# Hybrid layer: gated FFN, LRU and S5 mixer, second gated FFN

A Trainium2 kernel in Tile, and a series of changes to it. Each change is traced through the code, then its result is given.

The kernel works on features by tokens: eight 128-row feature tiles, each in two token halves of 512. Matrix operands are split into a rounded hi part and a remainder lo, and the large products use a seven-product 2×2 block scheme whose moving-operand sums are prepared once and kept in the `act` slots. Matmuls accumulate in eight PSUM banks, the Vector and Scalar engines evacuate and gate them, and intermediates travel through DRAM tiles. `Plan` records every call, derives its dependences from overlapping accesses, and puts the calls into one order in which a call starts only when its predecessors are done and its tiles have slots. `issue` emits the calls in that order, and the framework adds the semaphores.

## The inputs

The reference program's inputs, by name, type and shape:

~~~text
x: float32 [1, 1024, 1024]
c: float32 [1, 1024]
mod_w: float32 [1, 1024, 9216]
mod_b: float32 [1, 9216]
norm1_g: float32 [1, 1024]
ffn1_w_up: float32 [1, 1024, 5632]
ffn1_w_down: float32 [1, 2816, 1024]
norm2_g: float32 [1, 1024]
w_in: float32 [1, 1024, 4608]
b_in: float32 [1, 4608]
conv_w: float32 [1, 4, 1024]
conv_b: float32 [1, 1024]
lru_w_r: float32 [1, 16, 64, 64]
lru_b_r: float32 [1, 1024]
lru_w_i: float32 [1, 16, 64, 64]
lru_b_i: float32 [1, 1024]
lru_lambda: float32 [1, 1024]
proj_a: float32 [1, 1024, 1024]
s5_a_re: float32 [1, 32, 64]
s5_a_im: float32 [1, 32, 64]
s5_log_dt: float32 [1, 32]
s5_b_re: float32 [1, 32, 64, 16]
s5_b_im: float32 [1, 32, 64, 16]
s5_c_re: float32 [1, 32, 16, 64]
s5_c_im: float32 [1, 32, 16, 64]
s5_d: float32 [1, 512]
glu_w: float32 [1, 512, 512]
glu_b: float32 [1, 512]
proj_b: float32 [1, 512, 1024]
w_out: float32 [1, 1024, 1024]
norm3_g: float32 [1, 1024]
ffn2_w_up: float32 [1, 1024, 5632]
ffn2_w_down: float32 [1, 2816, 1024]
final_g: float32 [1024]
~~~

## The kernel

This version passes the check below. Parts that the changes do not touch are left out, as marked.

~~~python
from bisect import bisect_left
from contextlib import ExitStack, contextmanager
from heapq import heappop, heappush
import concourse.bass as bass
import concourse.tile as tile
from concourse import mybir
from concourse._compat import with_exitstack
from concourse.masks import make_identity
F32 = mybir.dt.float32
F32R = mybir.dt.float32r
BF16 = mybir.dt.bfloat16
AF = mybir.ActivationFunctionType
ALU = mybir.AluOpType
P = 128
D = 1024
ND = D // P
S = 1024
H = 512
FF = 2816
NF = FF // P
EPS = 1e-6
WEIGHTS_AHEAD = 200
SIDE_AHEAD = 140
SUMS_AHEAD = 300
GATED_AHEAD = 100
SAME_TABLE = 100
LAST = 2
M_OUT = 2
W_ALONE, W_PAIRED = 2, 6
PROJ_A = ((0, 4), (1, 5), (2, 6), (3, 7))
OUT_POOL = ((), (0, 1, 2, 3, 4, 5, 6, 7), (1, 4, 7))
LED2 = 2
S5_RATE, LRU_RATE = 0.7, 1.0
GLU_AFTER = 6
IN_ORDER = tuple(
    (k, int(n)) for k, n in (v.split() for v in (
        "xa 0", "mgb 0", "xa 1", "xa 2", "mgb 1", "xa 3", "xa 4", "mgb 2", "xa 5", "xa 6",
        "mgb 3", "xa 7", "mgb 4", "mgb 5", "mgb 6", "mgb 7",
    ))
)
SETUP_RATE, MOD_RATE, GAIN_RATE, LATE_RATE = 1.0, 0.14, 0.1, 0.16
TAGS = {
    "act": (65, 512), "tmp": (6, 512), "sd": (1, 512), "wr": (4, 1024), "wh": (8, 512), "wl": (8, 512),
    "mw": (1, 1024), "re": (2, 512), "cb": (1, 128), "ps": (8, 512),
}
PARTS = (
    ((6, True), (6, False), (6, True), (4, False)),
    ((6, True), (6, True), (6, True), (4, False)),
)
COLS = {}
_n = 0
for _name, _w in (
    ("norm1_g", 8), ("norm2_g", 8), ("norm3_g", 8), ("final_g", 8), ("mod_b", 72),
    ("b_in", 36), ("conv_w", 32), ("conv_b", 8), ("lru_b_r", 8), ("lru_b_i", 8),
    ("lru_lambda", 8), ("glu_b", 4), ("s5_d", 16), ("s5_a_re", 16), ("s5_a_im", 16),
    ("s5_log_dt", 16),
):
    COLS[_name] = (_n, _w)
    _n += _w
NCOLS = _n
class Plan:
    ENGINES = {"vector": "DVE", "scalar": "ACT", "gpsimd": "POOL", "tensor": "PE", "sync": "SP"}
    LATENCY = {
        "vector": (127, 130), "scalar": (143, 130), "gpsimd": (102, 190), "tensor": (0, 120),
    }
    FLEXIBLE = ("vector", "scalar", "gpsimd")
    LANDING = 1800
    SUM_ISSUE = 1000.0
    EXTRA = {"vector": 0.0, "scalar": 0.0, "gpsimd": 600.0}
    TABLES = {
        AF.Silu: "silu", AF.Sigmoid: "sigmoid", AF.Exp: "exp", AF.Tanh: "exp",
        AF.Sqrt: "sqrt", AF.Gelu_apprx_tanh: "gelu",
    }
    class Engine:
        def __init__(self, plan, name):
            self.plan, self.name = plan, name
        def __getattr__(self, method):
            return lambda *a, **k: self.plan.record(self.name, method, a, k)
# ... lines 79 to 88 left out
    def group(self):
        self.open = []
        yield
        calls, self.open = self.open, None
        if calls:
            self.add(calls)
    @contextmanager
    def ahead(self, n):
        self.early += n
        yield
        self.early -= n
    def record(self, engine, method, args, kwargs):
        call = (engine, method, args, kwargs)
        if self.open is None:
            self.add([call])
        else:
            self.open.append(call)
    def either(self, *calls):
        self.other[len(self.ops)] = {c[0]: [c] for c in calls}
        self.add([calls[0]])
    def two(self, op, out, a, b):
        self.vector.tensor_tensor(out, a, b, op)
    def plus(self, out, src):
        self.gpsimd.dma_start(out, src, accum_op=ALU.add)
    def rounded(self, out, src):
        self.scalar.activation(out, src, AF.Copy)
# ... lines 115 to 135 left out
        def hit(a, b):
            return a[0] < b[1] and b[0] < a[1] and a[2] < b[3] and b[2] < a[3]
        def inside(a, b):
            return b[0] <= a[0] and a[1] <= b[1] and b[2] <= a[2] and a[3] <= b[3]
# ... lines 140 to 181 left out
    def switches(self, n, table):
        _, method, args, _ = self.ops[n][0][0]
        return method == "activation" and self.TABLES.get(args[2], table) != table
# ... lines 185 to 191 left out
        def wide(a):
            return hasattr(a, "tensor") and a.space != bass.MemoryType.PSUM and (
                a.shape[1:] == args[0].shape[1:] or a.shape[-1] > 1
            )
# ... lines 196 to 200 left out
    def order(self):
# ... lines 202 to 219 left out
        for n in range(n_ops):
            if not waits[n]:
                heappush(ready[engine[n]], (ops[n][3], n))
        busy = {e: False for e in self.ENGINES}
# ... lines 224 to 227 left out
        def fits(n):
            want = {}
            for t in needs[n]:
                want[self.tag[t]] = want.get(self.tag[t], 0) + 1
            return all(
                len(free[g]) - k >= bisect_left(queue[g], n) for g, k in want.items()
            )
# ... lines 235 to 247 left out
        while done < n_ops:
# ... lines 249 to 332 left out
            while events and events[0][0] <= now:
# ... lines 334 to 344 left out
                for u in users[n]:
                    if (engine[u] == engine[n] and not dma) != (kind == 1):
                        continue
                    waits[u] -= 1
                    if not waits[u]:
                        heappush(ready[engine[u]], (ops[u][3], u))
        self.length = now
        return order
    def calls(self, n):
        return self.other[n][self.chosen[n]] if n in self.chosen else self.ops[n][0]
    def place(self, a):
        if not (hasattr(a, "offset") and hasattr(a, "tensor") and a.tensor.name in self.tiles):
            return a
        return bass.AP(self.tiles[a.tensor.name].bitcast(a.dtype).tensor, a.offset, a.ap)
    def issue(self, tc):
        with tc.manual_schedule():
            for n in self.order():
                calls, names = self.calls(n), self.ops[n][2]
                for t in names:
                    if self.first[t] == n:
                        home = self.home[t]
                        tag, shape, dt = self.tag[t], *self.shape[t]
                        self.tiles[t] = self.pools[tag].tile(
# ... lines 368 to 373 left out
class Layer:
    def __init__(self, ctx, tc, io):
# ... lines 376 to 378 left out
        self.const = ctx.enter_context(tc.tile_pool(name="const", bufs=1))
        self.sp = ctx.enter_context(tc.tile_pool(name="act", bufs=1))
        self.pp = ctx.enter_context(
            tc.tile_pool(name="psum", bufs=1, space=bass.MemoryType.PSUM)
# ... lines 383 to 387 left out
        self.dp = ctx.enter_context(tc.tile_pool(name="dram", bufs=1, space=bass.MemoryType.DRAM))
    def spread(self, job, rate):
        self.jobs.append([job, rate, 0.0])
    def tick(self):
        for j in list(self.jobs):
            j[2] += j[1]
            while j[2] >= 1.0 - 1e-9:
                j[2] -= 1.0
                if next(j[0], self) is self:
                    self.jobs.remove(j)
                    break
    def finish_jobs(self):
        for job, _, _ in self.jobs:
            for _ in job:
                pass
        self.jobs = []
    def name(self, s):
        self.uid += 1
        return f"{s}_{self.uid}"
    def new(self, tag, n=None, dt=F32):
        shape = [P, n or TAGS[tag][1]]
        t = self.nc.pools[tag].tile(shape, dt, tag=f"{tag}0", name=self.name(tag))
        self.nc.tag[t.name], self.nc.shape[t.name] = tag, (shape, dt)
        return t
    def act(self, dt=F32):
        return self.new("act", dt=dt)
    def tmp(self, dt=F32, n=H):
        return self.new("tmp", n, dt)
    def bank(self):
        return self.new("ps")
    def split_pair(self, src, n=H):
        t = self.new("mw", dt=F32R)
        self.nc.scalar.activation(t[:, :n], src, AF.Copy)
        self.nc.vector.tensor_sub(t[:, n : 2 * n], src, t.bitcast(F32)[:, :n])
        return t.bitcast(F32)[:, : 2 * n]
    def con(self, s, shape, dt=F32):
        return self.const.tile(shape, dt, tag=s, name=s)
    def col(self, name, i, n=1):
        a, _ = COLS[name]
        return self.cols[:, a + i : a + i + n]
    def weight(self, src, n=1024):
        with self.nc.ahead(WEIGHTS_AHEAD):
            raw = self.new("wr")
            self.nc.sync.dma_start(raw[:, :n], src)
            return [self.split_weight(raw[:, c : min(c + 512, n)]) for c in range(0, n, 512)]
    def split_weight(self, raw):
        n = raw.shape[1]
        hi = self.new("wh", dt=F32R)[:, :n]
        lo = self.new("wl", dt=F32R)[:, :n]
        self.nc.rounded(hi, raw)
        self.nc.two(ALU.subtract, lo, raw, hi.bitcast(F32))
        return hi, lo
    def side_weight(self, src, n):
        with self.nc.ahead(SIDE_AHEAD):
            raw = self.act()[:, :n]
            self.nc.sync.dma_start(raw, src)
            hi, lo = self.act(F32R)[:, :n], self.act(F32R)[:, :n]
            self.nc.rounded(hi, raw)
            self.nc.two(ALU.subtract, lo, raw, hi.bitcast(F32))
            return [(hi, lo)]
    def mm(self, ps, w, x, first, last, onto=False):
        self.nc.tensor.matmul(ps, lhsT=w, rhs=x, start=first, stop=last, skip_group_check=onto)
    def products(self, banks, w, c, xs, first, last, onto=False):
        hi, lo = w[c // 512]
        cols = slice(c % 512, c % 512 + P)
        with self.nc.group():
# ... lines 454 to 456 left out
            for ps, x in zip(banks, xs):
                self.mm(ps, lo[:, cols], x[0], False, last, onto)
    def split(self, src, into=None):
        hi, lo = into or (self.act(F32R), self.act(F32R))
        self.nc.rounded(hi, src)
        self.nc.two(ALU.subtract, lo, src, hi.bitcast(F32))
        return hi, lo
    def pair_weights(self, srcs):
        nc = self.nc
        n = srcs[0].shape[1] // 2
        with nc.ahead(WEIGHTS_AHEAD):
            a, b = self.new("wr"), self.new("wr")
            s1 = self.new("re")[:, :n]
            nc.sync.dma_start(b[:, : 2 * n], srcs[1])
            nc.sync.dma_start(a[:, : 2 * n], srcs[0])
            a1, a2, b1, b2 = a[:, :n], a[:, n : 2 * n], b[:, :n], b[:, n : 2 * n]
            nc.scalar.activation(s1, b1, AF.Copy)
            nc.scalar.activation(b1, b1, AF.Copy, scale=-1.0)
            nc.plus(b1, srcs[0][:, :n])
            nc.plus(s1, srcs[1][:, n : 2 * n])
            w = {1: self.split_weight(a1)}
            nc.scalar.activation(a1, b2, AF.Copy, scale=-1.0)
            nc.plus(a1, b1)
            w[2] = self.split_weight(a2)
            nc.plus(a2, a1)
            w[6] = self.split_weight(a1)
            w[7] = self.split_weight(b1)
            w[5] = self.split_weight(s1)
            w[4] = self.split_weight(b2)
            w[3] = self.split_weight(a2)
            return {k: [v] for k, v in w.items()}
    def pair_operands(self, b11, b21, b12, b22, known):
        nc = self.nc
        xs = {k: [] for k in range(1, 8)}
        xs.update(known)
        for i, (p, q, r, s) in enumerate(zip(b11, b21, b12, b22)):
            t1, t2 = self.act(), self.act()
            nc.two(ALU.subtract, t1, r, p)
            nc.two(ALU.subtract, t2, t1, s)
            nc.two(ALU.subtract, r, s, r)
            for k, t in ((1, p), (2, q), (3, s)):
                if k not in known:
                    xs[k].append(self.split(t))
            t4 = self.tmp() if i == len(b11) - 1 else q
            nc.two(ALU.add, t4, t2, q)
            for k, t in ((6, t2), (7, r), (5, t1), (4, t4)):
                xs[k].append(self.split(t))
        return xs
    def pair_operands_by_product(self, b11, b21, b12, b22):
        nc = self.nc
        split = lambda ts: [self.split(t) for t in ts]
        xs = {1: split(b11)}
        t1 = [self.act() for _ in b11]
        for t, r, p in zip(t1, b12, b11):
            nc.two(ALU.subtract, t, r, p)
        t2 = [self.act() for _ in b11]
        for t, a, v in zip(t2, t1, b22):
            nc.two(ALU.subtract, t, a, v)
        xs[6] = split(t2)
        xs[2] = split(b21)
        for r, v in zip(b12, b22):
            nc.two(ALU.subtract, r, v, r)
        xs[7] = split(b12)
        xs[5] = split(t1)
        for q, t in zip(b21, t2):
            nc.two(ALU.add, q, t, q)
        xs[4] = split(b21)
        xs[3] = split(b22)
        return xs
    def pair(self, w, xs):
        nc = self.nc
        def product(ps, k, onto=False):
            n = len(xs[k])
            for i in range(n):
                self.products([ps], w[k], i * P, [xs[k][i]], not onto and i == 0, i == n - 1, onto)
        a, b, c, d = (self.bank() for _ in range(4))
        s1, u2, s5 = self.tmp(), self.tmp(), self.tmp()
        product(a, 1)
        with nc.ahead(SUMS_AHEAD):
            nc.scalar.activation(s1, a, AF.Copy)
        self.tick()
        product(b, 6)
        with nc.ahead(SUMS_AHEAD):
            nc.vector.tensor_add(u2, b, s1)
        self.tick()
        product(a, 2, True)
        self.tick()
        product(b, 7, True)
        with nc.ahead(SUMS_AHEAD):
            nc.vector.tensor_add(s1, b, s1)
        self.tick()
        product(c, 5)
        with nc.ahead(SUMS_AHEAD):
            nc.vector.tensor_add(s5, c, s1)
        self.tick()
        product(d, 4)
        with nc.ahead(SUMS_AHEAD):
            nc.vector.tensor_add(s1, s1, d)
        self.tick()
        product(c, 3, True)
        with nc.ahead(SUMS_AHEAD):
            nc.vector.tensor_add(u2, c, u2)
        self.tick()
        return a, u2, s1, s5
    def modulation(self, i, d, tag="mw"):
        nc = self.nc
        raw = self.new(tag)
        nc.sync.dma_start(raw, self.io["mod_w"][i * 8 + d])
        m = self.mods[:, i * 8 + d : i * 8 + d + 1]
        nc.vector.scalar_tensor_tensor(
# ... lines 567 to 577 left out
    def mod(self, i, d):
        return self.mods[:, i * 8 + d : i * 8 + d + 1]
    def square(self, st, x, d, rows=False):
# ... lines 581 to 588 left out
        if rows or d < ND - 1:
            acc = self.act()[:, :n]
            nc.two(ALU.add, acc, st[0], sq)
            st[0] = acc
        if rows:
            return
        if d == ND - 2:
            hi, lo = self.tmp(F32R)[:, :n], self.tmp(F32R)[:, :n]
            nc.scalar.activation(hi, acc, AF.Copy)
            nc.vector.tensor_sub(lo, acc, hi.bitcast(F32))
            st[1] = self.bank()
            for b in range(n // P):
                c = slice(b * P, (b + 1) * P)
                out = st[1][:, 2 * b : 2 * b + 2]
                self.mm(out, hi[:, c], self.ones, b == 0, False, b > 0)
                self.mm(out, lo[:, c], self.ones, False, True, b > 0)
        if d == ND - 1:
            for b in range(n // P):
                self.mm(
                    st[1][:, 2 * b : 2 * b + 2], sq[:, b * P : (b + 1) * P],
                    self.ones.bitcast(F32), False, True, True,
                )
    def root(self, out, sums):
        self.nc.scalar.activation(out, sums, AF.Sqrt, bias=self.eps, scale=1.0 / D)
    def rstd_rows(self, st):
        nc = self.nc
        hi, lo = self.tmp(F32R), self.tmp(F32R)
        nc.scalar.activation(hi, st[0], AF.Copy)
        nc.vector.tensor_sub(lo, st[0], hi.bitcast(F32))
        ps = self.bank()
        self.mm(ps, self.ones_p, hi, True, False)
        self.mm(ps, self.ones_p, lo, False, True)
        root = self.tmp()
        self.root(root, ps)
        r = self.act()
        nc.vector.reciprocal(r, root)
        return r
    def rstd(self, ps, n):
# ... lines 627 to 632 left out
        for b in range(k):
            self.mm(
                out[:, b * P : (b + 1) * P], r[:, 2 * b : 2 * b + 1].to_broadcast([P, P]),
                self.ident, True, True,
            )
        return out
    def modulate(self, x, r, l, d):
        nc = self.nc
        if r is not None:
            nc.vector.tensor_mul(x, x, r)
        hi, lo = self.act(F32R), self.act(F32R)
        nc.scalar.activation(
            x, x, AF.Identity, bias=self.mod(3 * l, d),
            scale=self.gsc[:, l * 8 + d : l * 8 + d + 1],
        )
        nc.rounded(hi, x)
        nc.two(ALU.subtract, lo, x, hi.bitcast(F32))
        return hi, lo
    def gate(self, f, h, a, b, pa):
        nc = self.nc
        s = self.tmp() if pa else a
        nc.scalar.activation(s, a, AF.Silu)
        nc.vector.tensor_mul(s, s, b)
        nc.sync.dma_start(self.g_d[f][:, h * H : (h + 1) * H], s)
    def lead(self, srcs, u, done):
        ws = [self.weight(src) for src in srcs]
        banks = [self.bank() for _ in ws]
        for k in range(ND):
            for w, b in zip(ws, banks):
                self.products([b], w, k * P, [u[0][k]], k == 0, k == ND - 1)
            self.tick()
        for i, b in enumerate(banks):
            done(0, i, b)
        for i, w in enumerate(ws):
            b = self.bank()
            for k in range(ND):
                self.products([b], w, k * P, [u[1][k]], k == 0, k == ND - 1)
                if k % 4 == 3:
                    self.tick()
            done(1, i, b)
    def up_first(self, w_up, u):
        held = {}
        def done(h, i, b):
            if i % 2 == 0:
                held[h, i] = b
            else:
                self.gate(i // 2, h, held[h, i - 1], b, True)
        self.lead([w_up[i] for i in range(2 * LED2)], u, done)
    def tile_of(self, w, k_tiles, xs, c0=0, stride=P):
        b = [self.bank(), self.bank()]
        for k in range(k_tiles):
            c = c0 + k * stride
            self.products(b, w, c, [xs[0][k], xs[1][k]], k == 0, k == k_tiles - 1)
            if k % 2:
                self.tick()
        return b
    def up(self, w_up, u, t, f0, job=None):
        xs = self.pair_operands(
            t[0][:4], t[0][4:], t[1][:4], t[1][4:], {1: u[0][:4], 2: u[0][4:], 3: u[1][4:]}
        )
        for f in range(f0, NF):
            c11, c12, c21, c22 = self.pair(self.pair_weights([w_up[2 * f], w_up[2 * f + 1]]), xs)
            self.gate(f, 0, c11, c21, True)
            self.gate(f, 1, c12, c22, False)
            if job and f == f0:
                job()
    def gated(self, k, h):
        t = self.act()
        self.nc.sync.dma_start(t, self.g_d[k][:, h * H : (h + 1) * H])
        return t
    def down(self, w_down, src, xd, gain, on_x, pieces, parts):
        nc = self.nc
        x = [[None] * ND, [None] * ND]
        def tokens(h):
            return slice(h * H, (h + 1) * H)
        def load(at, d, h):
            x[h][d] = self.act()
            nc.sync.dma_start(x[h][d], at[d][:, tokens(h)])
        def finish(d, h, c, first):
            if xd is None:
                if first:
                    load(src, d, h)
                t = x[h][d]
                nc.vector.scalar_tensor_tensor(t, c, self.mod(gain, d), t, ALU.mult, ALU.add)
                return
            z = c if c.space != bass.MemoryType.PSUM else self.tmp()
            nc.scalar.activation(z, c, AF.Copy, scale=self.mod(gain, d))
            nc.plus(xd[d][:, tokens(h)], z)
        f0 = 0
        for n, paired in parts:
# ... lines 723 to 763 left out
class Small:
    MAGIC = 12582912.0
    def __init__(self, L, t, n):
        self.nc = L.nc
        self.free = [t[:, k : k + n] for k in range(0, t.shape[1], n)]
    def new(self):
        return self.free.pop(0)
    def drop(self, *vs):
        self.free.extend(vs)
    def tt(self, a, b, op, out=None):
        out = self.new() if out is None else out
        self.nc.vector.tensor_tensor(out, a, b, op)
        return out
    def mul(self, a, b, out=None):
        return self.tt(a, b, ALU.mult, out)
    def add(self, a, b, out=None):
        return self.tt(a, b, ALU.add, out)
    def sub(self, a, b, out=None):
        return self.tt(a, b, ALU.subtract, out)
    def ts(self, a, s0, op0, s1=None, op1=None, out=None):
        out = self.new() if out is None else out
        if op1 is None:
            self.nc.vector.tensor_scalar(out, a, s0, None, op0)
        else:
            self.nc.vector.tensor_scalar(out, a, s0, s1, op0, op1)
        return out
    def stt(self, a, s, b, op0, op1, out=None):
        out = self.new() if out is None else out
        self.nc.vector.scalar_tensor_tensor(out, a, s, b, op0, op1)
        return out
    def round(self, a, scale):
        n = self.ts(a, scale, ALU.mult, self.MAGIC, ALU.add)
        return self.ts(n, self.MAGIC, ALU.subtract, out=n)
    def series(self, cs, x):
        q = self.ts(x, cs[0], ALU.mult)
        for c in cs[1:]:
            self.stt(q, c, x, ALU.add, ALU.mult, out=q)
        return q
# ... lines 802 to 840 left out
    def cmul(self, a, b, out=None):
        re, im = out if out is not None else (self.new(), self.new())
        t, v = self.mul(a[0], b[0]), self.mul(a[1], b[1])
        w, y = self.mul(a[0], b[1]), self.mul(a[1], b[0])
        self.sub(t, v, out=re)
        self.add(w, y, out=im)
        self.drop(t, v, w, y)
        return re, im
# ... lines 849 to 857 left out
def wide(v, *shape):
    return v.to_broadcast([v.shape[0], *shape])
def s5_setup(L):
    nc = L.nc
    L.stv_d = L.dp.tile([8, P, 1024], F32, name="stv_d")
    L.sty_d = L.dp.tile([8, P, 1536], F32, name="sty_d")
    L.e_d = L.dp.tile([8, P, 1024], F32, name="e_d")
# ... lines 865 to 939 left out
        def wq(x):
            return wide(x.rearrange("p (q o) -> p q o", o=1), 16, 16)
# ... lines 942 to 953 left out
        def pwr(c):
            return wide(tab[:, t, c, q : q + 2].rearrange("p q (j o) -> p q j o", o=1), 2, 4, 16)
        def val(c):
            return wide(src[:, c, q : q + 2].rearrange("p q (o h) -> p q o h", o=1), 2, 4, 16)
# ... lines 958 to 982 left out
            nc.vector.tensor_copy(cv[r, 0, :, g], st["c"][r, 0, q : q + 2])
            nc.vector.tensor_scalar(
                cv[r, 1, :, g], st["c"][r, 1, q : q + 2], -1.0, None, ALU.mult
            )
        st[n] = z, y, cb
    def products(n):
        q = 2 * n
        z, y, cb = st.pop(n)
        ps = L.bank()
        for k in range(4):
            c = slice(k * P, k * P + P)
            nc.tensor.transpose(ps[:, c], z[:, c], L.ident)
        nc.scalar.dma_start(L.stv_d[n], L.split_pair(ps))
        yield
        ps = L.bank()
        for p in range(2):
            for c in range(2):
                L.mm(
                    ps[:, p * 32 : p * 32 + 32],
                    z[:, (c * 2 + p) * P : (c * 2 + p + 1) * P],
                    cb[:, (c * 2 + p) * 32 : (c * 2 + p + 1) * 32],
                    c == 0, c == 1,
                )
        t = L.new("sd")[:, :256]
        nc.gpsimd.memset(t, 0.0)
        tv = t.rearrange("p (q c) -> p q c", q=2)
        yield
        kv = ps[:, :64].rearrange("p (q c) -> p q c", q=2)
        nc.vector.tensor_copy(tv[:, :, 96:128], kv)
        for j in range(3):
            for i in range(j + 1):
                k = 32 * (3 - j + i)
                nc.vector.tensor_copy(
                    tv[32 * i : 32 * i + 32, :, 32 * j : 32 * j + 32], kv[k : k + 32]
                )
        for p in range(2):
            nc.vector.scalar_tensor_tensor(
                tv[:, p], L.ident, L.col("s5_d", q + p), tv[:, p], ALU.mult, ALU.add
            )
        nc.scalar.dma_start(L.sty_d[n][:, :1024], L.split_pair(y))
        yield
        nc.scalar.dma_start(L.sty_d[n][:, 1024:], L.split_pair(t, 256))
    def phases(n):
        q = 2 * n
        low, high = st["tabs"]
        e = L.new("mw")
        for o, (i, j), op in ((0, (0, 1), ALU.subtract), (1, (1, 0), ALU.add)):
            h, t = e[:, o * H : (o + 1) * H], L.new("sd")
            for out, k, c in ((h, 0, i), (t, 1, j)):
                nc.vector.tensor_mul(
                    out.rearrange("p (q a b) -> p q a b", q=2, a=16),
                    wide(low[:, k, q : q + 2].rearrange("p q (o b) -> p q o b", o=1), 2, 16, 16),
                    wide(high[:, c, q : q + 2].rearrange("p q (a o) -> p q a o", o=1), 2, 16, 16),
                )
            nc.two(op, h, h, t)
            yield
        nc.scalar.dma_start(L.e_d[n], e)
    yield from params()
    for n in range(8):
        yield
        yield from unit(n)
        yield
        yield from phases(n)
        yield from products(n)
def softplus_scales(L):
    v = Small(L, L.new("sd"), 8)
    lam = L.col("lru_lambda", 0, 8)
    neg = v.ts(lam, -1.0, ALU.mult)
    mx = v.tt(lam, neg, ALU.max)
# ... lines 1052 to 1064 left out
class Mixer:
    def __init__(self, L, u, t, x1_d):
        self.L, self.nc, self.u, self.t, self.x1_d = L, L.nc, u, t, x1_d
        dp = L.dp
        self.xb_d = dp.tile([4, P, 4, 256], F32, name="xb_d")
        self.y_d = dp.tile([4, P, 4, 256], F32, name="y_d")
        self.ya_d = dp.tile([8, P, S], F32, name="ya_d")
        self.ga_d = dp.tile([8, P, S], F32, name="ga_d")
        self.mga_d = dp.tile([8, P, S], F32, name="mga_d")
        self.mgb_d = dp.tile([8, P, S], F32, name="mgb_d")
        self.m_d = dp.tile([8, P, S], F32, name="m_d")
        self.q_d = dp.tile([8, P, S], F32, name="q_d")
        self.u_d = dp.tile([8, P, H], F32, name="u_d")
        self.lru = {}
        self.s5 = {}
    def w_in(self, i):
        return self.L.weight(self.L.io["w_in"][i])
    def put_xb(self, m, h, ps):
        L, nc = self.L, self.nc
        t = L.tmp()
        nc.scalar.activation(
            t.rearrange("p (j c) -> p c j", j=4), ps.rearrange("p (c j) -> p c j", j=4),
            AF.Identity, bias=L.col("b_in", 16 + m),
        )
        nc.scalar.dma_start(
            self.xb_d[m][:, :, h * 128 : (h + 1) * 128], t.rearrange("p (j c) -> p j c", j=4)
        )
    def s5_load(self, n):
        L, nc = self.L, self.nc
        m, q = n // 2, (n % 2) * 2
        xs = L.act()
        for j in range(4):
            nc.sync.dma_start(
                xs[32 * j : 32 * j + 32].rearrange("p (q c) -> p q c", q=2),
                self.xb_d[m].rearrange("(q h) j c -> j h q c", q=4)[j, :, q : q + 2],
            )
        x = L.split(xs)
        w = [(self.constant(L.stv_d[n], 0), self.constant(L.stv_d[n], 1))]
        e = L.new("mw")
        nc.sync.dma_start(e, L.e_d[n])
        self.s5[n] = x, w, e[:, :512], e[:, 512:]
    def s5_units(self):
        self.s5_load(0)
        for n in range(8):
            yield
            yield from self.s5_state(n)
            if n < 7:
                self.s5_load(n + 1)
            yield
            self.s5_out(n)
    def constant(self, src, k):
        t = self.L.act(F32R)
        self.nc.sync.dma_start(t.bitcast(F32), src[:, k * 512 : k * 512 + 512])
        return t
    def s5_state(self, n):
# ... lines 1120 to 1122 left out
        for c in range(2):
            b = L.bank()
            for p in range(2):
                cs = slice(p * 256, p * 256 + 256)
                k = (c * 2 + p) * P
                L.products([b[:, cs]], w, k, [(x[0][:, cs], x[1][:, cs])], True, True)
            vs.append(b)
        gs = []
# ... lines 1131 to 1144 left out
        for (a, b), op in (((0, 1), ALU.subtract), ((1, 0), ALU.add)):
            f, t = L.tmp(), L.tmp()
            nc.two(ALU.mult, f, gs[a], er)
            nc.two(ALU.mult, t, gs[b], ei)
            o = L.tmp()
            ov = o.rearrange("p (q c) -> p q c", q=2)
# ... lines 1151 to 1153 left out
            nc.vector.tensor_tensor(ov[:, :, 1:], fv[:, :, :255], tv[:, :, :255], op)
            hs.append(L.split(o))
            yield
        wy = [(self.constant(L.sty_d[n], 0), self.constant(L.sty_d[n], 1))]
        wt = self.constant(L.sty_d[n], 2)
        self.s5[n] = x, hs, wy, [(wt[:, :256], wt[:, 256:])]
    def s5_out(self, n):
# ... lines 1161 to 1163 left out
        b = L.bank()
        for p in range(2):
            cs = slice(p * 256, p * 256 + 256)
            for i, (w, k, v) in enumerate((
                (wt, p * P, x), (wy, p * P, hs[0]), (wy, (2 + p) * P, hs[1]),
            )):
                L.products(
                    [b[:, cs]], w, k, [(v[0][:, cs], v[1][:, cs])], i == 0, i == 2
                )
        y = L.tmp()
        nc.scalar.activation(y, b, AF.Gelu_apprx_tanh)
        for j in range(4):
            nc.scalar.dma_start(
                self.y_d[m].rearrange("(q h) j c -> j h q c", q=4)[j, :, q : q + 2],
                y[32 * j : 32 * j + 32].rearrange("p (q c) -> p q c", q=2),
            )
    def glu(self):
        L, nc = self.L, self.nc
        ys, sp = [], [[], []]
        for k in range(4):
            t = [L.act(), L.act()]
            for g in range(2):
                nc.sync.dma_start(
                    t[g].rearrange("p (j c) -> p j c", j=2), self.y_d[k][:, 2 * g : 2 * g + 2]
                )
                sp[g].append(L.split(t[g]))
            ys.append(t)
        for n in range(4):
            b = L.tile_of(L.weight(L.io["glu_w"][n], 512), 4, sp)
            for g in range(2):
                s = L.tmp()
                nc.scalar.activation(s, b[g], AF.Sigmoid, bias=L.col("glu_b", n))
                nc.two(ALU.mult, ys[n][g], ys[n][g], s)
        out = [[], []]
        for h in range(2):
            for n in range(4):
                hi, lo = L.act(F32R), L.act(F32R)
                hv = hi.rearrange("p (c j) -> p j c", j=4)
                lv = lo.rearrange("p (c j) -> p j c", j=4)
                hb = hi.bitcast(F32).rearrange("p (c j) -> p j c", j=4)
                for g in range(2):
# ... lines 1205 to 1207 left out
                    nc.vector.tensor_sub(lv[:, js], src, hb[:, js])
                out[h].append((hi, lo))
        return out
    def conv(self, n, ps):
        L, nc = self.L, self.nc
        xa, xc = [], []
        for h in range(2):
            t = L.tmp()
# ... lines 1216 to 1263 left out
    def scan(self, n):
# ... lines 1265 to 1268 left out
        for h in range(2):
            nc.two(ALU.mult, ix[h], ix[h], w[h])
            nc.vector.tensor_tensor_scan(
                w[h], a[h], ix[h], 0.0 if h == 0 else w[0][:, H - 1 : H], ALU.mult, ALU.add
            )
            g = self.load(self.ga_d, n, h)
            nc.two(ALU.mult, g, g, w[h])
            nc.sync.dma_start(self.ya_d[n][:, h * H : (h + 1) * H], g)
            yield
    def recurrence(self):
# ... lines 1279 to 1282 left out
                self.gates(k)
                yield
            for k in (n, n + 1):
                self.decay(k)
                yield
            for k in (n, n + 1):
                yield from self.scan(k)
    def run(self):
        L, nc, u = self.L, self.nc, self.u
        io = L.io
        L.lead([io["w_in"][16 + m] for m in range(4)], u, lambda h, m, b: self.put_xb(m, h, b))
        t = self.t
        xs = L.pair_operands(
            t[0][:4], t[0][4:], t[1][:4], t[1][4:], {1: u[0][:4], 2: u[0][4:], 3: u[1][4:]}
        )
        for k in range(4):
            for i, v in enumerate(u[1][k]):
                nc.scalar.dma_start(self.u_d[2 * k + i], v.bitcast(F32))
        s5 = self.s5_units()
        L.spread(s5, S5_RATE)
        for dst, i0, fn in ((self.ga_d, 8, AF.Gelu_apprx_tanh), (self.mga_d, 20, AF.Sigmoid)):
            for i in range(i0, i0 + 8, 2):
                c11, c12, c21, c22 = L.pair(
                    L.pair_weights([io["w_in"][i], io["w_in"][i + 1]]), xs
                )
                for e, h, c in ((0, 0, c11), (1, 1, c22), (1, 0, c21), (0, 1, c12)):
                    z = L.tmp() if (e, h) == (0, 0) else c
                    nc.scalar.activation(z, c, fn, bias=L.col("b_in", i + e))
                    nc.sync.dma_start(dst[i - i0 + e][:, h * H : (h + 1) * H], z)
        for k in range(4):
            u[1][k] = tuple(L.act(F32R) for _ in range(2))
            for i, v in enumerate(u[1][k]):
                nc.sync.dma_start(v.bitcast(F32), self.u_d[2 * k + i])
        self.convolved = 0
        L.spread(self.recurrence(), LRU_RATE)
        for kind, n in IN_ORDER:
            b = L.tile_of(self.w_in(n if kind == "xa" else 28 + n), ND, u)
            if kind == "xa":
                self.conv(n, b)
                self.convolved = n + 1
                continue
            for h in range(2):
                z = L.act()
                nc.scalar.activation(z, b[h], AF.Sigmoid, bias=L.col("b_in", 28 + n))
                nc.sync.dma_start(self.mgb_d[n][:, h * H : (h + 1) * H], z)
            if n == GLU_AFTER:
                for _ in s5:
# ... lines 1330 to 1332 left out
        for p in range(4):
            wp = L.weight(io["proj_b"][p])
            for e in range(2):
                d = 2 * p + e
                b = L.tile_of(wp, 4, yb, c0=e * P, stride=256)
                for h in range(2):
                    r = self.load(self.mgb_d, d, h)
                    nc.vector.tensor_mul(r, r, b[h])
                    nc.sync.dma_start(self.q_d[d][:, h * H : (h + 1) * H], r)
        ya = [[self.load(self.ya_d, n, h) for n in range(8)] for h in range(2)]
        ya = L.pair_operands_by_product(ya[0][:4], ya[0][4:], ya[1][:4], ya[1][4:])
        m = [[None] * 8, [None] * 8]
        for p, pair in enumerate(PROJ_A):
            c11, c12, c21, c22 = L.pair(L.pair_weights([io["proj_a"][d] for d in pair]), ya)
            for e, h, c in ((0, 0, c11), (1, 1, c22), (1, 0, c21), (0, 1, c12)):
                d = pair[e]
                t = self.load(self.mga_d, d, h)
                nc.vector.tensor_mul(t, t, c)
                if p < M_OUT:
                    nc.plus(self.q_d[d][:, h * H : (h + 1) * H], t)
                    with nc.ahead(GATED_AHEAD):
                        m[h][d] = self.load(self.q_d, d, h)
                else:
                    r = self.load(self.q_d, d, h)
                    nc.two(ALU.add, t, t, r)
                    m[h][d] = t
        ms = [[None] * 8, [None] * 8]
        for i in range(4):
            for h, k in ((0, i), (0, i + 4), (1, i + 4), (1, i)):
                ms[h][k] = L.split(m[h][k])
        x = [[None] * 8, [None] * 8]
        st = [[], []]
        u3 = L.u3 = [[], []]
        def put(d, h, ps):
            r = self.load(self.x1_d, d, h)
            t = L.tmp() if d < W_PAIRED else L.act()
            nc.vector.scalar_tensor_tensor(t, ps, L.mod(5, d), r, ALU.mult, ALU.add)
            nc.sync.dma_start(L.x2_d[d][:, h * H : (h + 1) * H], t)
            L.square(st[h], t, d, True)
            x[h][d] = self.load(L.x2_d, d, h) if d < W_PAIRED else t
            if d == ND - 1:
                s = L.rstd_rows(st[h])
# ... lines 1375 to 1381 left out
        for i in range(4):
            one = L.pair_operands(
                *[[m[h][k]] for h, k in ((0, i), (0, i + 4), (1, i), (1, i + 4))],
                {1: [ms[0][i]], 2: [ms[0][i + 4]], 3: [ms[1][i + 4]]},
# ... lines 1386 to 1401 left out
        return x
    def load(self, src, n, h):
        t = self.L.act()
        self.nc.sync.dma_start(t, src[n][:, h * H : (h + 1) * H])
        return t
def mixer(L, u, t, x1_d):
    return Mixer(L, u, t, x1_d).run()
@with_exitstack
def hybrid_layer(ctx: ExitStack, tc: tile.TileContext, io):
    L = Layer(ctx, tc, io)
# ... lines 1412 to 1427 left out
    def load_x(h, d):
        t = L.act()
        nc.sync.dma_start(t, io["x"][d][:, h * H : (h + 1) * H])
        x[h].append(t)
# ... lines 1432 to 1471 left out
    def step(h, k):
        u[h].append(L.modulate(x[h][k], None, 0, k))
        for f in range(2):
            for j in range(2):
                L.products(
                    [banks[h][f][j]], ws[2 * f + j], k * P, [u[h][k]],
                    k == 0, k == ND - 1,
                )
# ... lines 1480 to 1499 left out
    g_d = [L.dp.tile([NF, P, S], F32, name=f"g_d{i}") for i in range(2)]
    x1_d = L.dp.tile([ND, P, S], F32, name="x1_d")
    L.x2_d = L.dp.tile([ND, P, S], F32, name="x2_d")
    L.g_d = g_d[0]
    for f in range(2):
        for h in range(2):
            L.gate(f, h, *banks[h][f], True)
    def modulations(cols):
        for c in cols:
            L.modulation(*c)
            yield
    def background():
        L.spread(s5_setup(L), SETUP_RATE)
        L.spread(modulations([(i, d) for i in (2, 4, 3) for d in range(8)]), MOD_RATE)
    st = [[], []]
    u2 = [[], []]
    def on_x(d, h, x):
        L.square(st[h], x[h][d], d, True)
        if d == ND - 1:
            r = L.rstd_rows(st[h])
            for e in range(ND):
                nc.scalar.dma_start(x1_d[e][:, h * H : (h + 1) * H], x[h][e])
                u2[h].append(L.modulate(x[h][e], r, 1, e))
    L.up(w_up, u, x, 2, background)
    L.finish_jobs()
    x = L.down(
        io["ffn1_w_down"], io["x"], None, 2, on_x, [(h, slice(0, H)) for h in range(2)], PARTS[0]
    )
    L.spread(modulations([(i, d) for i in (5, 7, 6) for d in range(8)]), LATE_RATE)
    t = mixer(L, u2, x, x1_d)
    pieces = [(0, slice(0, H))] + [(1, slice(i * H // LAST, (i + 1) * H // LAST)) for i in range(LAST)]
    st3 = [[] for _ in pieces]
    def on_out(d, p, x):
        h, c = pieces[p]
        L.square(st3[p], x[h][d][:, c], d)
        if d == ND - 1:
# ... lines 1536 to 1543 left out
            for e in range(ND):
# ... lines 1545 to 1547 left out
                else:
# ... lines 1549 to 1551 left out
                    )
                queue = nc.sync if e % 2 else nc.scalar
                queue.dma_start(io["out"][e][:, h * H + c.start : h * H + c.stop], o)
    w_up = io["ffn2_w_up"]
    L.g_d = g_d[1]
    L.spread(modulations([(8, d) for d in range(8)]), GAIN_RATE)
    L.up_first(w_up, L.u3)
    L.up(w_up, L.u3, t, LED2)
# ... lines 1560 to 1562 left out
def _lay_out(inputs):
    import numpy as np
    a = {k: np.asarray(v) for k, v in inputs.items()}
    def cols(v, n):
        return v.reshape(n, P).T
    def units(w):
        k, n = w.shape
        return np.ascontiguousarray(
            w.reshape(k // P, P, n // P, P).transpose(2, 1, 0, 3).reshape(n // P, P, k)
        )
    def up(w):
        u = units(w)
        return np.ascontiguousarray(
            np.stack([u[:NF], u[NF:]], axis=1).reshape(2 * NF, P, D)
        )
    def down(w):
        return np.ascontiguousarray(
            w.reshape(NF, P, ND, P).transpose(2, 1, 0, 3).reshape(ND, P, NF * P)
        )
    def states(v):
        return v.reshape(16, P).T
    vec = {
# ... lines 1585 to 1590 left out
        "s5_d": np.tile(a["s5_d"][0].reshape(16, 32).T, (4, 1)),
# ... lines 1592 to 1600 left out
    def by_state(v):
        return v.reshape(16, P, 16).transpose(1, 0, 2).reshape(P, 256)
# ... lines 1603 to 1624 left out
def kernel(**inputs):
# ... lines 1626 to 1630 left out
    io = {
        k: nc.dram_tensor(f"in_{k}", v.shape, F32, kind="ExternalInput").ap()
        for k, v in arrays.items()
    }
    io["out"] = nc.dram_tensor("out", (ND, P, S), F32, kind="ExternalOutput").ap()
# ... lines 1636 to 1641 left out
~~~

## The check

Each version is built for the chip and then run in the instruction-level simulator with its race detector on. The run must end, and the outputs must be finite and agree with the reference within bounds. A version can fail by a data race (a PSUM bank conflict among them), a semaphore race, a deadlock, NaN or inf, wrong values, a read of memory that it has not written, or a refusal by the build. The simulator fills memory that was never written with NaN and refuses most reads of bytes that still belong to an earlier tile. Tile gives a tile its slot at its first write; tiles of one tag take their slots in the order in which the code first writes them, while other ready work may be reordered; a deadlock over slots is found when the kernel is built.

## Change 1, to the kernel above

This one passes the check and is taken as given; a later change starts from it.

~~~diff
--- before.py
+++ after.py
@@ -30,12 +30,13 @@
 PROJ_A = ((0, 4), (1, 5), (2, 6), (3, 7))
 OUT_POOL = ((), (0, 1, 2, 3, 4, 5, 6, 7), (1, 4, 7))
 LED2 = 2
-S5_RATE, LRU_RATE = 0.7, 1.0
+S5_RATE, LRU_RATE = 0.65, 1.0
 GLU_AFTER = 6
+MGB_PAIRED = 2
 IN_ORDER = tuple(
     (k, int(n)) for k, n in (v.split() for v in (
-        "xa 0", "mgb 0", "xa 1", "xa 2", "mgb 1", "xa 3", "xa 4", "mgb 2", "xa 5", "xa 6",
-        "mgb 3", "xa 7", "mgb 4", "mgb 5", "mgb 6", "mgb 7",
+        "xa 0", "mgb 2", "xa 1", "xa 2", "mgb 3", "xa 3", "xa 4", "mgb 4", "xa 5", "xa 6",
+        "mgb 5", "xa 7", "mgb 6", "mgb 7",
     ))
 )
 SETUP_RATE, MOD_RATE, GAIN_RATE, LATE_RATE = 1.0, 0.14, 0.1, 0.16
@@ -44,7 +45,7 @@
     "mw": (1, 1024), "re": (2, 512), "cb": (1, 128), "ps": (8, 512),
 }
 PARTS = (
-    ((6, True), (6, False), (6, True), (4, False)),
+    ((6, False), (6, True), (6, True), (4, False)),
     ((6, True), (6, True), (6, True), (4, False)),
 )
 COLS = {}
@@ -502,10 +503,12 @@
             for k, t in ((6, t2), (7, r), (5, t1), (4, t4)):
                 xs[k].append(self.split(t))
         return xs
-    def pair_operands_by_product(self, b11, b21, b12, b22):
+    def pair_operands_by_product(self, b11, b21, b12, b22, known=()):
         nc = self.nc
         split = lambda ts: [self.split(t) for t in ts]
-        xs = {1: split(b11)}
+        xs = dict(known)
+        if not known:
+            xs[1] = split(b11)
         t1 = [self.act() for _ in b11]
         for t, r, p in zip(t1, b12, b11):
             nc.two(ALU.subtract, t, r, p)
@@ -513,7 +516,8 @@
         for t, a, v in zip(t2, t1, b22):
             nc.two(ALU.subtract, t, a, v)
         xs[6] = split(t2)
-        xs[2] = split(b21)
+        if not known:
+            xs[2] = split(b21)
         for r, v in zip(b12, b22):
             nc.two(ALU.subtract, r, v, r)
         xs[7] = split(b12)
@@ -521,7 +525,8 @@
         for q, t in zip(b21, t2):
             nc.two(ALU.add, q, t, q)
         xs[4] = split(b21)
-        xs[3] = split(b22)
+        if not known:
+            xs[3] = split(b22)
         return xs
     def pair(self, w, xs):
         nc = self.nc
@@ -687,7 +692,7 @@
                 self.tick()
         return b
     def up(self, w_up, u, t, f0, job=None):
-        xs = self.pair_operands(
+        xs = self.pair_operands_by_product(
             t[0][:4], t[0][4:], t[1][:4], t[1][4:], {1: u[0][:4], 2: u[0][4:], 3: u[1][4:]}
         )
         for f in range(f0, NF):
@@ -992,7 +997,7 @@
         for k in range(4):
             c = slice(k * P, k * P + P)
             nc.tensor.transpose(ps[:, c], z[:, c], L.ident)
-        nc.scalar.dma_start(L.stv_d[n], L.split_pair(ps))
+        nc.sync.dma_start(L.stv_d[n], L.split_pair(ps))
         yield
         ps = L.bank()
         for p in range(2):
@@ -1083,10 +1088,10 @@
         L, nc = self.L, self.nc
         t = L.tmp()
         nc.scalar.activation(
-            t.rearrange("p (j c) -> p c j", j=4), ps.rearrange("p (c j) -> p c j", j=4),
+            t.rearrange("p (j c) -> p j c", j=4), ps.rearrange("p (c j) -> p j c", j=4),
             AF.Identity, bias=L.col("b_in", 16 + m),
         )
-        nc.scalar.dma_start(
+        nc.sync.dma_start(
             self.xb_d[m][:, :, h * 128 : (h + 1) * 128], t.rearrange("p (j c) -> p j c", j=4)
         )
     def s5_load(self, n):
@@ -1173,7 +1178,7 @@
         y = L.tmp()
         nc.scalar.activation(y, b, AF.Gelu_apprx_tanh)
         for j in range(4):
-            nc.scalar.dma_start(
+            nc.sync.dma_start(
                 self.y_d[m].rearrange("(q h) j c -> j h q c", q=4)[j, :, q : q + 2],
                 y[32 * j : 32 * j + 32].rearrange("p (q c) -> p q c", q=2),
             )
@@ -1292,16 +1297,19 @@
         io = L.io
         L.lead([io["w_in"][16 + m] for m in range(4)], u, lambda h, m, b: self.put_xb(m, h, b))
         t = self.t
-        xs = L.pair_operands(
+        xs = L.pair_operands_by_product(
             t[0][:4], t[0][4:], t[1][:4], t[1][4:], {1: u[0][:4], 2: u[0][4:], 3: u[1][4:]}
         )
         for k in range(4):
             for i, v in enumerate(u[1][k]):
-                nc.scalar.dma_start(self.u_d[2 * k + i], v.bitcast(F32))
+                nc.sync.dma_start(self.u_d[2 * k + i], v.bitcast(F32))
         s5 = self.s5_units()
         L.spread(s5, S5_RATE)
-        for dst, i0, fn in ((self.ga_d, 8, AF.Gelu_apprx_tanh), (self.mga_d, 20, AF.Sigmoid)):
-            for i in range(i0, i0 + 8, 2):
+        for dst, i0, fn, n in (
+            (self.ga_d, 8, AF.Gelu_apprx_tanh, 8), (self.mga_d, 20, AF.Sigmoid, 8),
+            (self.mgb_d, 28, AF.Sigmoid, MGB_PAIRED),
+        ):
+            for i in range(i0, i0 + n, 2):
                 c11, c12, c21, c22 = L.pair(
                     L.pair_weights([io["w_in"][i], io["w_in"][i + 1]]), xs
                 )
@@ -1518,7 +1526,7 @@
         if d == ND - 1:
             r = L.rstd_rows(st[h])
             for e in range(ND):
-                nc.scalar.dma_start(x1_d[e][:, h * H : (h + 1) * H], x[h][e])
+                nc.sync.dma_start(x1_d[e][:, h * H : (h + 1) * H], x[h][e])
                 u2[h].append(L.modulate(x[h][e], r, 1, e))
     L.up(w_up, u, x, 2, background)
     L.finish_jobs()
~~~

## Change 2, to the kernel above

~~~diff
--- before.py
+++ after.py
@@ -38,7 +38,7 @@
         "mgb 3", "xa 7", "mgb 4", "mgb 5", "mgb 6", "mgb 7",
     ))
 )
-SETUP_RATE, MOD_RATE, GAIN_RATE, LATE_RATE = 1.0, 0.14, 0.1, 0.16
+SETUP_RATE, MOD_RATE, GAIN_RATE, LATE_RATE = 1.0, 0.18, 0.1, 0.2
 TAGS = {
     "act": (65, 512), "tmp": (6, 512), "sd": (1, 512), "wr": (4, 1024), "wh": (8, 512), "wl": (8, 512),
     "mw": (1, 1024), "re": (2, 512), "cb": (1, 128), "ps": (8, 512),
@@ -1346,15 +1346,14 @@
             c11, c12, c21, c22 = L.pair(L.pair_weights([io["proj_a"][d] for d in pair]), ya)
             for e, h, c in ((0, 0, c11), (1, 1, c22), (1, 0, c21), (0, 1, c12)):
                 d = pair[e]
-                t = self.load(self.mga_d, d, h)
+                t, r = self.load(self.mga_d, d, h), self.load(self.q_d, d, h)
                 nc.vector.tensor_mul(t, t, c)
+                nc.two(ALU.add, t, t, r)
                 if p < M_OUT:
-                    nc.plus(self.q_d[d][:, h * H : (h + 1) * H], t)
+                    nc.sync.dma_start(self.m_d[d][:, h * H : (h + 1) * H], t)
                     with nc.ahead(GATED_AHEAD):
-                        m[h][d] = self.load(self.q_d, d, h)
+                        m[h][d] = self.load(self.m_d, d, h)
                 else:
-                    r = self.load(self.q_d, d, h)
-                    nc.two(ALU.add, t, t, r)
                     m[h][d] = t
         ms = [[None] * 8, [None] * 8]
         for i in range(4):
~~~

It raises MOD_RATE and LATE_RATE, loads r beside t for every proj_a tile, adds them on chip, and for the early pairs stores the sum to m_d and reloads it instead of accumulating into q_d. Two things are to be checked: whether the act slots suffice with t and r requested while the ya operands are live, and whether each m_d load follows its store and returns the full sum.

The `ya` call passes no known products, so seven entries of four hi/lo pairs hold 56 of 65 `act` slots until the last of the four `PROJ_A` pairs. In the two early pairs each tile takes `t`, then `r`, then the reloaded `m[h][d]`, which stays. Before the eighth reload seven are held, and 56 + 7 + 2 is exactly 65. In the third pair eight are held: `t` is slot 65 and `r` must wait. The fourth `L.pair` needs no `act` slot. It takes four PSUM banks, the third pair's last one being free once `t` is multiplied by it, and three `tmp` tiles beside three, six in all. Its `product(a, 1)` is the last reader of `xs[1]`, so slots come free and `r` proceeds.

`t` is multiplied by `c` and `r` is added before the store. Store and load name the same slice of `self.m_d[d]`, so the load depends on the store. The Trainium skill's page "DMA: Bandwidth & Descriptors" states that a full completion increment means the data has landed, and the load waits for that. In this loop `q_d` is now only read, and the raised rates trace no modulation later.

Verdict: it passes the check.

Result: the version passed the check.

## Change 3, on top of change 2

~~~diff
--- before.py
+++ after.py
@@ -600,8 +600,8 @@
             for b in range(n // P):
                 c = slice(b * P, (b + 1) * P)
                 out = st[1][:, 2 * b : 2 * b + 2]
-                self.mm(out, hi[:, c], self.ones, b == 0, False, b > 0)
-                self.mm(out, lo[:, c], self.ones, False, True, b > 0)
+                self.mm(out, hi[:, c], self.ones, True, False)
+                self.mm(out, lo[:, c], self.ones, False, True)
         if d == ND - 1:
             for b in range(n // P):
                 self.mm(
~~~

It makes every hi matmul in square's d == ND - 2 step start its own accumulation group in the st[1] bank, and drops skip_group_check from the hi and lo matmuls there. Two things are to be checked: whether each hi and lo pair forms a complete group of its own, and whether the d == ND - 1 matmuls find has_written set on every block's columns so that they add to the earlier sums.

In the `d == ND - 2` step each block's `out` is two fp32 columns of the one bank `st[1]`, over 128 partitions. The hi matmul has start set and overwrites its columns; the lo matmul follows without start and adds. Each pair alone therefore leaves the right sum of the first seven feature tiles.

The Trainium skill's page "PSUM — Partial Sum Buffer" states that a starting matmul clears the written bits of the whole 2 KiB bank on the quadrants it writes, leaving the data. For n = 512 the starts of blocks 1, 2 and 3 each clear the bits of the blocks before. After the loop only columns 6 and 7 have theirs set. The `d == ND - 1` matmuls run with start false: block 3 adds, but blocks 0, 1 and 2 find clear bits and overwrite.

`on_out` squares one piece of 512 tokens and two of 256, so 384 + 128 + 128 = 640 tokens keep only the last tile's 128 squares out of 1024. `root` takes the square root of that small sum, its reciprocal is too large, and those outputs are scaled wrongly.

Verdict: it gives wrong values.

Result: the version gave wrong values.

~~~text
output 0 (1, 1024, 1024): relative error 1.479e+00 (under 2e-2 is asked for); farthest at (0, 835, 578): 743.1158447265625 for 231.7628173828125
~~~

## Change 4, on top of change 1

~~~diff
--- before.py
+++ after.py
@@ -997,7 +997,7 @@
         for k in range(4):
             c = slice(k * P, k * P + P)
             nc.tensor.transpose(ps[:, c], z[:, c], L.ident)
-        nc.sync.dma_start(L.stv_d[n], L.split_pair(ps))
+        nc.scalar.dma_start(L.stv_d[n], L.split_pair(ps))
         yield
         ps = L.bank()
         for p in range(2):
@@ -1024,9 +1024,9 @@
             nc.vector.scalar_tensor_tensor(
                 tv[:, p], L.ident, L.col("s5_d", q + p), tv[:, p], ALU.mult, ALU.add
             )
-        nc.scalar.dma_start(L.sty_d[n][:, :1024], L.split_pair(y))
+        nc.sync.dma_start(L.sty_d[n][:, :1024], L.split_pair(y))
         yield
-        nc.scalar.dma_start(L.sty_d[n][:, 1024:], L.split_pair(t, 256))
+        nc.sync.dma_start(L.sty_d[n][:, 1024:], L.split_pair(t, 256))
     def phases(n):
         q = 2 * n
         low, high = st["tabs"]
@@ -1041,7 +1041,7 @@
                 )
             nc.two(op, h, h, t)
             yield
-        nc.scalar.dma_start(L.e_d[n], e)
+        nc.sync.dma_start(L.e_d[n], e)
     yield from params()
     for n in range(8):
         yield
~~~

It returns the stv_d store to nc.scalar and moves the two sty_d stores and the e_d store to nc.sync. Two things are to be checked: whether the single mw slot passes from each split_pair or phases tile to its next user without a circular wait between queues, and whether s5_load and s5_state read stv_d, sty_d and e_d only after the stores have landed.

One `mw` slot serves, per unit, `e` in `phases` and then three `split_pair` tiles in `products`, with `raw` tiles of `modulation` in between. A `split_pair` tile is written by the Scalar engine, then by the Vector engine, and its store is the last reader. With one slot, `fits` admits only the head of the tag's queue, once the holder's reader is done. The `stv_d` store therefore precedes, in ACT's stream, the activation that opens the next `split_pair`. The `e_d` and `sty_d` stores precede any `raw` load on SP that reuses their slot. Every wait points backward in the one sequence that `issue` emits, so the two queues form no circle.

`split_pair(ps)` fills 1024 columns of `stv_d[n]`. `sty_d[n]` gets 1024 and 512 of its 1536, and `e_d[n]` gets 1024. `s5_load` reads `stv_d` in two pieces of 512 and `e_d` whole, and `s5_state` reads `sty_d` as pieces 0, 1 and 2. `L.finish_jobs()` exhausts `s5_setup` before `mixer`, so every load is recorded after its stores and waits for their completion.

Verdict: it passes the check.

Result: the version passed the check.

## Change 5, on top of change 4

~~~diff
--- before.py
+++ after.py
@@ -997,7 +997,7 @@
         for k in range(4):
             c = slice(k * P, k * P + P)
             nc.tensor.transpose(ps[:, c], z[:, c], L.ident)
-        nc.scalar.dma_start(L.stv_d[n], L.split_pair(ps))
+        nc.sync.dma_start(L.stv_d[n], L.split_pair(ps))
         yield
         ps = L.bank()
         for p in range(2):
@@ -1178,7 +1178,7 @@
         y = L.tmp()
         nc.scalar.activation(y, b, AF.Gelu_apprx_tanh)
         for j in range(4):
-            nc.sync.dma_start(
+            nc.scalar.dma_start(
                 self.y_d[m].rearrange("(q h) j c -> j h q c", q=4)[j, :, q : q + 2],
                 y[32 * j : 32 * j + 32].rearrange("p (q c) -> p q c", q=2),
             )
@@ -1297,7 +1297,7 @@
         io = L.io
         L.lead([io["w_in"][16 + m] for m in range(4)], u, lambda h, m, b: self.put_xb(m, h, b))
         t = self.t
-        xs = L.pair_operands_by_product(
+        xs = L.pair_operands(
             t[0][:4], t[0][4:], t[1][:4], t[1][4:], {1: u[0][:4], 2: u[0][4:], 3: u[1][4:]}
         )
         for k in range(4):
~~~

It moves the stv_d store to nc.sync and the y_d stores to nc.scalar, and builds Mixer.run's xs with pair_operands instead of pair_operands_by_product. Two things are to be checked: whether pair_operands' in-place updates of r and q and its tmp for the last t4 give correct operands within the act and tmp slots, and whether glu reads y_d only after the four stores of each unit.

`pair_operands` computes `t1` = r − p and `t2` = t1 − s, then overwrites r with s − r. Nothing later needs the old r. `t4` = t2 + q goes into q, or into a `tmp` when i is 3. Entries 1, 2 and 3 come from `u`, whose tiles are not touched. Each i takes two work tiles and eight split tiles, and frees p, q, r, s, `t1` and `t2`, a net four. From 48 `act` slots the totals are 52, 56, 60 and 64. In the last i the count, taken in code order, starts at 60, does not pass 64, and fits 65. The extra tile is one of six `tmp` slots, freed after its split.

`s5_out` writes `y` once and issues four stores, one per j, all reading that tile. `for _ in s5:` under `if n == GLU_AFTER:` exhausts the units, so 32 stores are recorded. A load in `glu` covers two values of j over a whole `y_d[k]`, so it overlaps four stores from two units and waits for each completion. The `stv_d` store, now on SP, is still recorded before `L.finish_jobs()` returns, ahead of every `s5_load`.

Verdict: it passes the check.

Result: the version passed the check.
